# A change to a kernel

A Trainium2 kernel in raw Bass. Each change is traced through the code before it is run; then its result is given, and at the end why.

## The inputs

From the reference program:

~~~python
D_MODEL = 1024
BATCH = 1
SEQ = 512
DEPTH = 1
MIX_WIDTH = D_MODEL
HEAD_DIM = 64
N_HEADS = (MIX_WIDTH // 2) // HEAD_DIM
N_KV_HEADS = 2
ATTN_WIDTH = N_HEADS * HEAD_DIM
KV_WIDTH = N_KV_HEADS * HEAD_DIM
CONV_CH = MIX_WIDTH - ATTN_WIDTH
CONV_GROUPS = CONV_CH // HEAD_DIM
CONV_W = 31
IN_WIDTH = ATTN_WIDTH + 2 * KV_WIDTH + 2 * CONV_CH
Q_BLOCK = 128
GRID_W = 64
ROPE_THETA = 10000.0
ROPE_AXIS_DIM = HEAD_DIM // 2
N_KEYS = 128
N_EXPERTS = N_KEYS * N_KEYS
PEER_HEADS = 8
PEER_DQ = 256
PEER_TOPK = 16
TOKEN_CHUNK = 128
EPS = 1e-6
NORM_EPS = 1e-6
RWKV_HEAD = 64
RWKV_HEADS = D_MODEL // RWKV_HEAD
RWKV_DIM = RWKV_HEADS * RWKV_HEAD
DECAY_LORA = 64
ICLR_LORA = 64
GATE_LORA = 160
GN_EPS = 64e-5
RWKV_SPLIT = (RWKV_DIM, RWKV_DIM, RWKV_DIM, DECAY_LORA, ICLR_LORA, GATE_LORA)
RWKV_COLS = sum(RWKV_SPLIT)
NSA_HEAD = 64
NSA_HEADS = D_MODEL // NSA_HEAD
NSA_GROUPS = 4
NSA_HPG = NSA_HEADS // NSA_GROUPS
NSA_KV = NSA_GROUPS * NSA_HEAD
CMP_BLOCK = 32
SLC_BLOCK = 64
def setup_inputs(seed=0):
    out = dict(first_inputs(seed))
    for name, value in second_inputs(seed + 1).items():
        if name != "x":
            out[name + "_2"] = value
    return out
def setup_inputs(seed=0):
    import zlib
    import numpy as np
    out = dict(_drawn_inputs(seed))
    spreads = {}
    factors = {'q_norm_g': 7.224,
     'k_norm_g': 7.859,
     'conv_ln_b': 3.293,
     'rwkv_ln_b_2': 3.805,
     'cmp_pos_k_2': 8.0,
     'ffn_conv_b_2': 3.555}
    for name, (base, spread) in spreads.items():
        noise = np.random.default_rng([zlib.crc32(name.encode()), seed]).standard_normal(out[name].shape)
        drawn = base * np.exp(spread * noise) if base else spread * noise
        out[name] = __import__('jax').numpy.asarray(drawn.astype(out[name].dtype))
    for name, factor in factors.items():
        out[name] = (out[name] * factor).astype(out[name].dtype)
    return out
~~~

## The kernel

This version passes the check below. Parts that the changes do not touch are left out, as marked.

~~~python
import math
from contextlib import ExitStack
import numpy as np
import concourse.bass as bass
from concourse import mybir
F32 = mybir.dt.float32
BF16 = mybir.dt.bfloat16
U32 = mybir.dt.uint32
ALU = mybir.AluOpType
ACT = mybir.ActivationFunctionType
AX = mybir.AxisListType.X
P = 128
D = 1024
S = 512
NT = S // P
KD = D // P
# ... lines 17 to 19 left out
ATT = NH * HD
QKV = ATT + 2 * NKV * HD
CONV_CH = 512
KC = CONV_CH // P
TAPS = 31
PAD = (TAPS - 1) // 2
GRID_W = 64
# ... lines 27 to 32 stand in the diff
NSA_COLS = 2608
NSA_HEADS, NSA_G = 16, 4
GN_EPS = 64e-5
CMP_BLOCK, CMP_STRIDE = 32, 16
N_CMP = (S - CMP_BLOCK) // CMP_STRIDE + 1
D_FF = 2816
KF = D_FF // P
# ... lines 40 to 54 left out
def pairs(eng, lo, hi, body):
    n = (hi - lo) // 2
    if n > 1:
        with eng.Fori(0, n) as i:
            body(2 * i + lo, lo % 2, i + lo // 2)
            body(2 * i + (lo + 1), (lo + 1) % 2, i + (lo + 1) // 2)
        lo += 2 * n
    for c in range(lo, hi):
        body(c, c % 2, c // 2)
def at(step, least):
    return not isinstance(step, int) or step >= least
class Core:
    def __init__(self, nc, dram, ctx):
        self.nc, self.dram, self.ctx = nc, dram, ctx
        self.ps = ctx.enter_context(nc.psum_tensor("banks", [P, 8, 512], F32))
        self.sems = []
    def sb(self, name, shape, dt=F32):
        return self.ctx.enter_context(self.nc.sbuf_tensor(name, shape, dt))
    def sem(self, name):
        self.sems.append(self.nc.alloc_semaphore(name))
        return self.sems[-1]
# ... lines 76 to 82 left out
def load_constants(k):
    nc = k.nc
    k.cols = k.sb("cols", [P, N_COLUMNS])
    k.ident = k.sb("ident", [P, P])
    k.x = k.sb("x_tokens", [P, NT, D])
    k.xh = k.sb("act_hi", [P, KD, S], BF16)
    k.xl = k.sb("act_lo", [P, KD, S], BF16)
    loaded = k.sem("constants_loaded")
    with nc.Block() as block:
        @block.sync
        def _(sp):
            sp.dma_start(k.x[:], k.dram["x"].rearrange("(t p) d -> p t d", p=P)).then_inc(loaded, 16)
            sp.dma_start(k.cols[:], k.dram["cols"]).then_inc(loaded, 16)
            sp.dma_start(k.ident[:], k.dram["ident"]).then_inc(loaded, 16)
            sp.wait_ge(loaded, 48)
def normalize_to_columns(k, name, gain):
    nc, ps = k.nc, k.ps
    with ExitStack() as stage:
# ... lines 101 to 108 left out
        with nc.Block() as block:
            @block.scalar
            def _(act):
                for t in range(NT):
                    act.activation(xn[:, t, :], k.x[:, t, :], ACT.Square, accum_out=st[:, 0, t:t + 1]).then_inc(squares, 1)
                act.wait_ge(stats, 1)
                act.activation(st[:, 2, :], st[:, 1, :], ACT.Sqrt).then_inc(root, 1)
                for d in range(KD):
                    act.wait_ge(turned, d + 1)
                    act.activation(k.xh[:, d, :], ps[:, d, :], ACT.Copy, scale=k.col(gain, d)).then_inc(hi_done, 1)
# ... lines 119 to 132 left out
            def _(pe):
                for d in range(KD):
                    for t in range(NT):
                        if d == 0:
                            pe.wait_ge(scaled, t + 1)
                        last = pe.transpose(ps[:, d, t * P:(t + 1) * P], xn[:, t, d * P:(d + 1) * P], k.ident[:])
                    last.then_inc(turned, 1)
# ... lines 140 to 146 left out
def stream_product(k, name, runs, kt=KD, acts=None, helper=None, helper_frees=False, helper_waits=None, takes=4):
    nc, ps = k.nc, k.ps
# ... lines 149 to 154 left out
    with ExitStack() as stage:
# ... lines 156 to 167 left out
        taken = k.sem(f"{name}_bank_taken")
# ... lines 169 to 175 left out
        with nc.Block() as block:
            @block.sync
            def _(sp):
                def load(c, slot, turn, r, local):
                    if at(c, 2):
                        sp.wait_ge(lo_done, c + (QS - 2))
                    for a, src in r.source(local):
                        sp.dma_start(raw[:, slot, :, a:a + src.shape[-1]], src).then_inc(landed[slot], 16)
# ... lines 184 to 191 left out
            def _(act):
                def high(c, slot, turn, r, local):
                    if isinstance(c, int) and c == 0:
                        for q, rows in enumerate(quarters):
                            act.wait_ge(first_landed[q], 16 * pieces[0])
                            act.copy(wh[:, 0, rows, 0:r.width], raw[:, 0, rows, 0:r.width]).then_inc(hi_done, 1)
# ... lines 198 to 201 left out
                    act.copy(wh[:, slot, :, 0:r.width], raw[:, slot, :, 0:r.width]).then_inc(hi_done, 1)
                def help_chunk(c, slot, r, local):
                    for j in range(r.ops):
                        act.wait_ge(ready, 4 * c + (j + 1))
                        if helper_waits is not None:
                            helper_waits(act, taken, c, j)
# ... lines 208 to 216 left out
                def step(c, slot, turn, r, local):
                    high(c, slot, turn, r, local)
                    if isinstance(local, int) and local == 0:
                        before = runs[runs.index(r) - 1]
                        help_chunk(c - 1, 1 - slot, before, before.count - 1)
                    else:
                        help_chunk(c - 1, 1 - slot, r, local - 1)
# ... lines 224 to 228 left out
            def _(dve):
                def low(c, slot, r):
                    if isinstance(c, int) and c == 0:
                        for q, rows in enumerate(quarters):
                            dve.wait_ge(hi_done, q + 1)
                            dve.tensor_tensor(wl[:, 0, rows, 0:r.width], raw[:, 0, rows, 0:r.width],
                                              wh[:, 0, rows, 0:r.width], ALU.subtract).then_inc(lo_done, 1)
                        return
                    dve.wait_ge(hi_done, c + QS)
                    dve.tensor_tensor(wl[:, slot, :, 0:r.width], raw[:, slot, :, 0:r.width],
                                      wh[:, slot, :, 0:r.width], ALU.subtract).then_inc(lo_done, 1)
                def take_chunk(c, slot, r, local):
                    for j in range(r.ops):
# ... lines 242 to 246 left out
                        if last is not None:
                            last.then_inc(taken, 1)
                low(0, 0, runs[0])
                for r, s in zip(runs, starts):
                    def step(c, slot, turn, r=r, s=s):
                        low(c, slot, r)
                        take_chunk(c - 1, 1 - slot, r, c - 1 - s)
# ... lines 254 to 260 left out
            def _(pe):
                def rows_of_bank(slot, r, j, rows):
                    xh, xl = acts[j]
# ... lines 264 to 274 left out
                def product(c, slot, turn, r, local):
                    pe.wait_ge(lo_done, c + QS)
                    for j in range(r.ops):
                        if at(c, 2):
                            pe.wait_ge(helped if helper_frees else taken, 4 * c + (j - 7))
# ... lines 280 to 295 left out
def mix_heads_and_conv(k, qkv, ag):
    nc, ps = k.nc, k.ps
    NQK = NH + NKV
    with ExitStack() as stage:
        def sb(name, shape, dt=F32):
            return stage.enter_context(nc.sbuf_tensor(name, shape, dt))
# ... lines 302 to 331 left out
        expd = k.sem("att_exp")
# ... lines 333 to 347 left out
        with nc.Block() as block:
            @block.sync
            def _(sp):
                sp.dma_start(rope[:], k.dram["rope"].rearrange("(t p) c -> p t c", p=P)).then_inc(loaded, 16)
                sp.dma_start(gains[:], k.dram["qk_gains"]).then_inc(loaded, 16)
            @block.gpsimd
            def _(pool):
                pool.memset(hp[:, :, 0:PAD], 0.0)
                pool.memset(hp[:, :, PAD + S:], 0.0).then_inc(padded, 1)
            @block.vector
            def _(dve):
# ... lines 359 to 420 left out
                for c in range(4):
                    dve.wait_ge(att_hi, c + 1)
                    dve.tensor_tensor(k.xl[:, c, :], ps[:, c, :], k.xh[:, c, :], ALU.subtract).then_inc(att_lo, 1)
# ... lines 424 to 431 left out
                for t in range(NT):
                    dve.tensor_scalar(cv[:, t, :], ps[:, 4 + t, :], mv[:, t, 0:1], ln[:, 2, t:t + 1],
                                      ALU.subtract, ALU.mult).then_inc(conv_scaled, 1)
# ... lines 435 to 438 left out
            def _(act):
# ... lines 440 to 446 left out
                for c in range(2):
                    act.copy(kT[:, c, :], ps[:, 4 + c, :]).then_inc(qk_kept, 1)
                def exponent(u):
# ... lines 450 to 453 left out
                    act.activation(prob[:, u % 2, :], ps[:, u % 2, :], ACT.Exp, bias=negmax[:, t, h:h + 1],
                                   accum_out=rowsum[:, t, h:h + 1]).then_inc(expd, 1)
                def keep(u):
                    act.wait_ge(p_turned, u + 1)
                    if u >= 2:
                        act.wait_ge(summed, u - 1)
                    act.copy(probT[:, u % 2], ps[:, 2 + u % 2, :].rearrange("p (s t) -> p s t", t=P)).then_inc(p_kept, 1)
# ... lines 461 to 465 left out
                for c in range(4):
                    act.wait_ge(att_turned, c + 1)
                    act.copy(k.xh[:, c, :], ps[:, c, :]).then_inc(att_hi, 1)
                act.wait_ge(steps, DVE_LN_STEP)
                act.activation(ln[:, 1, :], ln[:, 0, :], ACT.Sqrt).then_inc(conv_root, 1)
                for c in range(KC):
# ... lines 472 to 475 left out
                    act.copy(k.xh[:, 4 + c, :], silu[:, c, :]).then_inc(conv_act, 1)
            @block.tensor
            def _(pe):
# ... lines 479 to 483 left out
                def score(u):
                    t, h = units[u]
                    pe.wait_ge(qk_kept, 6)
                    if u >= 2:
                        pe.wait_ge(expd, u - 1)
                    lo = HD * (h % 2)
                    pe.matmul(ps[:, u % 2, :], qT[lo:lo + HD, h // 2, t * P:(t + 1) * P],
                              kT[lo:lo + HD, h // 4, :], start=True, stop=True).then_inc(scored, 1)
                def turn(u):
                    pe.wait_ge(expd, u + 1)
# ... lines 494 to 498 left out
                def weigh(u):
# ... lines 500 to 508 left out
                score(0)
                for u in range(NU):
                    if u + 1 < NU:
                        score(u + 1)
                    turn(u)
                    if u >= 1:
                        weigh(u - 1)
                weigh(NU - 1)
                pe.wait_ge(normed, NT)
                for c in range(4):
                    for t in range(NT):
                        last = pe.transpose(ps[:, c, t * P:(t + 1) * P], att[:, t, c * P:(c + 1) * P], k.ident[:])
                    last.then_inc(att_turned, 1)
                pe.wait_ge(conv_done, KC * TAPS)
                for t in range(NT):
                    for c in range(KC):
                        last = pe.transpose(ps[:, 4 + t, c * P:(c + 1) * P], cv[:, c, t * P:(t + 1) * P], k.ident[:])
                    last.then_inc(conv_turned, 1)
                pe.wait_ge(conv_scaled, NT)
                for c in range(KC):
                    pe.wait_ge(att_lo, c + 1)
                    for t in range(NT):
                        last = pe.transpose(ps[:, c, t * P:(t + 1) * P], cv[:, t, c * P:(c + 1) * P], k.ident[:])
                    last.then_inc(conv_back, 1)
DVE_LN_STEP = 4 + 4 * NT + NT + NT + 2
def pick_experts(k, pq, sel):
    nc, ps = k.nc, k.ps
    NHH = 2 * PH
    with ExitStack() as stage:
        def sb(name, shape, dt=F32):
            return stage.enter_context(nc.sbuf_tensor(name, shape, dt))
        keys = sb("keys", [P, 2, NKEYS])
        iota16 = sb("iota16", [P, TOPK])
        sc = sb("key_scores", [P, 2, NHH, NKEYS])
        sc2 = sb("key_scores_rest", [P, NHH, NKEYS])
# ... lines 544 to 552 left out
        top = sb("pair_shifted", [P, PH, TOPK])
        ex = sb("pair_exp", [P, 2, PH, TOPK])
        tot = sb("pair_sum", [P, 2, PH])
        out = sb("picked", [P, 2, 3, PH * TOPK])
        loaded = k.sem("pick_loaded")
        scored = k.sem("keys_scored")
        kept = k.sem("keys_kept")
        steps = k.sem("pick_steps")
        sc_read = k.sem("keys_read")
        shifted = k.sem("pair_shifted_ready")
        expd = k.sem("pair_exp_ready")
# ... lines 564 to 595 stand in the diff
                    act.wait_ge(scored, t + 1)
                    if t >= 2:
# ... lines 598 to 616 stand in the diff
                def best_of(n, values, rest, best_v, best_i, turn):
                    def each(f):
                        for m in range(n):
                            last = f(m)
                        return last
                    turn(each(lambda m: dve.max(best_v[:, m, 0:8], values(m))))
                    each(lambda m: dve.max_index(best_i[:, m, 0:8], best_v[:, m, 0:8], values(m)))
# ... lines 624 to 626 left out
                def tile(t, slot, turn_no):
# ... lines 628 to 633 left out
                    dve.wait_ge(kept, t + 1)
# ... lines 635 to 641 left out
                    if at(t, 1):
                        dve.wait_ge(expd, t)
                    dve.tensor_tensor(top[:], best[:], best[:, :, 0:1].to_broadcast([P, PH, TOPK]),
                                      ALU.subtract).then_inc(shifted, 1)
# ... lines 646 to 649 left out
                    if at(t, 2):
                        dve.wait_ge(taken, t - 1)
# ... lines 652 to 660 left out
                    dve.wait_ge(expd, t + 1)
                    link(dve.tensor_reduce(tot[:, 0, :], ex[:, slot], AX, ALU.add))
                    link(dve.reciprocal(tot[:, 1, :], tot[:, 0, :]))
                    dve.tensor_tensor(out[:, slot, 2, :].rearrange("p (h k) -> p h k", k=TOPK), ex[:, slot],
# ... lines 665 to 669 left out
def spread_gates(k, sel):
    nc, ps = k.nc, k.ps
    NB = 8
    QUADS = TCH // 4
    with ExitStack() as stage:
        iota = stage.enter_context(nc.sbuf_tensor("iota", [P, NKEYS], F32))
        first = stage.enter_context(nc.sbuf_tensor("one_hot_first", [P, 2, NB, NKEYS], F32))
        second = stage.enter_context(nc.sbuf_tensor("one_hot_second", [P, 2, NB, NKEYS], F32))
# ... lines 678 to 684 left out
        kept = k.sem("quads_kept")
        stored = [k.sem(f"piece_stored{s}") for s in range(2)]
        with nc.Block() as block:
            @block.sync
            def _(sp):
                sp.dma_start(iota[:], k.dram["iota"]).then_inc(loaded, 16)
                def store(c, slot, turn):
                    sp.wait_ge(kept, QUADS * c + QUADS)
# ... lines 693 to 695 left out
                for s in range(2):
                    sp.wait_ge(stored[s], 16 * (S // TCH // 2))
            @block.vector
            def _(dve):
                dve.wait_ge(loaded, 16)
                row = iota[:].unsqueeze(1).to_broadcast([P, NB, NKEYS])
                def hot(which, i):
                    return sel[:, which, bass.ds(NB * i, NB)].unsqueeze(2).to_broadcast([P, NB, NKEYS])
                def batch(i, slot, turn):
                    if at(i, 2):
                        dve.wait_ge(gates_on, i - 1)
                    dve.tensor_tensor(second[:, slot], row, hot(1, i), ALU.is_equal).then_inc(second_hot, 1)
                    if at(i, 2):
# ... lines 709 to 712 left out
                pairs(dve, 2, S // NB, batch)
            @block.gpsimd
            def _(pool):
                for i in range(S // NB):
                    slot = i % 2
                    pool.wait_ge(second_hot, i + 1)
                    if i >= 2:
                        pool.wait_ge(spread, NB * (i - 1))
                    pool.tensor_tensor(gated[:, slot], second[:, slot],
                                       sel[:, 2, NB * i:NB * (i + 1)].unsqueeze(2).to_broadcast([P, NB, NKEYS]),
                                       ALU.mult).then_inc(gates_on, 1)
            @block.tensor
            def _(pe):
                def four_banks(i):
                    for b in range(8):
                        if at(i, 1):
                            pe.wait_ge(kept, 8 * i + (b - 7))
# ... lines 730 to 740 left out
            def _(act):
                def piece(c, slot, turn):
                    if at(c, 2):
                        act.wait_ge(stored[slot], 16 * turn)
                    for q in range(QUADS):
                        act.wait_ge(spread, TCH * c + (4 * q + 4))
                        act.copy(tab[:, slot, :, 4 * q:4 * q + 4].rearrange("p i t -> p t i"),
                                 ps[:, q % 8, :].rearrange("p (t i) -> p t i", i=NKEYS)).then_inc(kept, 1)
                piece(0, 0, 0)
                piece(1, 1, 0)
                pairs(act, 2, S // TCH, piece)
# ... lines 752 to 757 stand in the diff
        u_raw = sb("u_raw", [P, GROUP, KD, P])
        v_raw = sb("v_raw", [P, GROUP, D])
        uh = sb("u_hi", [P, 2, KD, P], BF16)
        ul = sb("u_lo", [P, 2, KD, P], BF16)
        vh = sb("v_hi", [P, 2, GROUP, D], BF16)
# ... lines 763 to 774 stand in the diff
        v_lo = k.sem("v_lo_done")
        h_ready = k.sem("h_ready")
        ge_done = k.sem("gelu_done")
        g_done = k.sem("gated_f32")
        w_hi = k.sem("gated_hi_done")
        w_lo = k.sem("gated_lo_done")
# ... lines 781 to 787 stand in the diff
            @block.gpsimd
            def _(pool):
# ... lines 790 to 802 stand in the diff
                                     ).then_inc(v_landed[j], 16)
                        if j == 0:
                            if at(g, 2):
                                sp.wait_ge(g_done, GROUP * g - GROUP)
# ... lines 807 to 815 stand in the diff
                    if is_past(i):
                        return
                    act.wait_ge(u_landed[j % GROUP], 16 * g + 16)
# ... lines 819 to 840 stand in the diff
                    if is_past(i):
                        return
                    dve.wait_ge(u_hi, i + 1)
                    dve.tensor_tensor(ul[:, j % 2], u_raw[:, j % GROUP], uh[:, j % 2], ALU.subtract).then_inc(u_lo, 1)
                def add_out(g):
# ... lines 846 to 863 stand in the diff
                        if j == 0 and at(g, 2):
                            dve.wait_ge(o_ready, 8 * g - 8)
                        dve.tensor_copy(wh[:, slot, j, :], gh[:, j % 2, :]).then_inc(w_hi, 1)
                        dve.wait_ge(w_hi, i + 1)
                        dve.tensor_tensor(wl[:, slot, j, :], gh[:, j % 2, :], wh[:, slot, j, :], ALU.subtract).then_inc(w_lo, 1)
# ... lines 869 to 890 stand in the diff
                                m = pe.matmul(ps[:, j, :], u[:, j % 2, d, :], x[:, d, :],
                                              start=(d == 0 and n == 0), stop=(d == KD - 1 and n == 2))
                        m.then_inc(h_ready, 1)
                def weigh(g, slot):
                    pe.wait_ge(w_lo, GROUP * g + GROUP)
                    for d in range(KD):
                        if at(g, 1) or d >= 4:
                            pe.wait_ge(o_added, 8 * g + (d - 3))
                        cols = slice(d * P, (d + 1) * P)
                        for j in range(GROUP):
                            for n, (v, w) in enumerate(((vh, wh), (vh, wl), (vl, wh))):
# ... lines 902 to 913 stand in the diff
    turned = k.sem("acc_turned")
    with nc.Block() as block:
        @block.tensor
        def _(pe):
            for t in range(NT):
                for h in range(2):
                    for c in range(4):
                        last = pe.transpose(ps[:, 2 * t + h, c * P:(c + 1) * P],
                                            acc[:, 4 * h + c, t * P:(t + 1) * P], k.ident[:])
                    last.then_inc(turned, 1)
        @block.vector
        def _(dve):
            for t in range(NT):
                for h in range(2):
                    dve.wait_ge(turned, 2 * t + h + 1)
                    cols = slice(h * 512, (h + 1) * 512)
                    dve.tensor_tensor(k.x[:, t, cols], ps[:, 2 * t + h, :], k.x[:, t, cols], ALU.add)
# ... lines 931 to 940 left out
            def _(sp):
                sp.dma_start(rows[:], k.dram[gain].unsqueeze(0).to_broadcast([P, D])).then_inc(loaded, 16)
            @block.scalar
            def _(act):
                for t in range(NT):
                    act.activation(tmp[:, t, :], src[:, t, :], ACT.Square, accum_out=st[:, 0, t:t + 1]).then_inc(squares, 1)
                act.wait_ge(steps, 1)
                act.activation(st[:, 2, :], st[:, 1, :], ACT.Sqrt).then_inc(root, 1)
# ... lines 949 to 1001 left out
def rwkv_projection(k, z):
# ... lines 1003 to 1005 left out
    with ExitStack() as stage:
        shifted = stage.enter_context(nc.sbuf_tensor("z_shifted", [P, 2, S + 1], F32))
# ... lines 1008 to 1010 left out
            def _(dve):
                dve.memset(shifted[:, :, 0:1], 0.0)
                dve.tensor_scalar(rest, k.cols[:, mu:mu + RZ], -1.0, 1.0, ALU.mult, ALU.add).then_inc(made, 1)
                ka = COLUMN_AT["rwkv_k_a_2"]
                dve.tensor_scalar(k.one_less[:, RZ:RZ + KD], k.cols[:, ka:ka + KD], -1.0, 1.0, ALU.mult, ALU.add)
# ... lines 1016 to 1029 left out
        def waits(act, taken, c, j):
            if at(c, 1) or j >= 2:
                act.wait_ge(taken, 4 * c + (j - 1))
        w = k.dram["w_in_2"]
        full = Chunks(6, 512, True, weight_columns(w, 0, 512), take)
        last = Chunks(1, RW_COLS - 3072, True, weight_columns(w, 3072, RW_COLS - 3072), take_last, ops=3)
        full.helper, last.helper = helper, helper_last
# ... lines 1037 to 1040 left out
        def _(act):
            act.activation(z[0:64, 24, :], z[0:64, 24, :], ACT.Tanh)
            act.activation(z[:, 25, :], z[:, 25, :], ACT.Sigmoid)
            act.activation(z[0:32, 26, :], z[0:32, 26, :], ACT.Sigmoid)
# ... lines 1045 to 1087 left out
    def wait(self, part, engine, j, name, before=0):
# ... lines 1089 to 1092 left out
    turn(0, 0, invert=True, chain=False, prepare=True)
# ... lines 1094 to 1096 left out
def rwkv_heads(k, z, oh, ol):
    nc, ps = k.nc, k.ps
# ... lines 1099 to 1101 left out
    with ExitStack() as stage:
        def sb(name, shape, dt=F32):
            return stage.enter_context(nc.sbuf_tensor(name, shape, dt))
# ... lines 1105 to 1156 left out
        with nc.Block() as block:
            @block.sync
            def _(sp):
# ... lines 1160 to 1169 left out
                sp.wait_ge(sems["chain", "tensor"], len(names) * KD)
# ... lines 1171 to 1173 left out
            def _(pool):
                pool.memset(ones[:], 1.0)
                pool.memset(fac2[:], 1.0)
                pool.memset(G2[0], 0.0).then_inc(cleared, 1)
                pool.wait_ge(spilled, 16)
                pool.memset(G2[1], 0.0).then_inc(cleared, 1)
            @block.vector
            def _(dve):
# ... lines 1182 to 1235 left out
                early = {1: square_root_argument, 3: decay_sums, 4: key_rate, 5: unit_keys, 6: keys_and_rates}
# ... lines 1237 to 1375 left out
            def _(act):
# ... lines 1377 to 1408 left out
                early = {1: weights, 2: decay_in, 3: rate, 4: root, 5: decays}
# ... lines 1410 to 1505 left out
            def _(pe):
# ... lines 1507 to 1524 left out
                early = {1: decay_in, 2: rate_in, 3: norm, 4: gate}
# ... lines 1526 to 1682 left out
def nsa_compress(k, ckv, kc, vblk):
    nc, ps = k.nc, k.ps
    with ExitStack() as stage:
        def sb(name, shape):
            return stage.enter_context(nc.sbuf_tensor(name, shape, F32))
# ... lines 1688 to 1695 left out
        loaded, cleared, summed, biased, hidden, spread, second, kept = [
# ... lines 1697 to 1699 left out
            def _(sp):
                sp.dma_start(pos[:], k.dram["cmp_pos"]).then_inc(loaded, 16)
                for n, name in enumerate(("cmp_w1_k", "cmp_w1_v")):
                    sp.dma_start(w1[:, n], k.dram[name].rearrange("(j p) h -> p j h", p=P)).then_inc(landed[n], 16)
                for n, name in enumerate(("cmp_w2_k", "cmp_w2_v")):
                    for half in range(2):
                        sp.dma_start(w2[:, n, half, :], k.dram[name]).then_inc(loaded, 16)
            @block.gpsimd
            def _(pool):
                pool.memset(hid[:], 0.0)
                pool.memset(vblk[:], 0.0).then_inc(cleared, 1)
# ... lines 1711 to 1747 left out
            def _(act):
                act.wait_ge(cleared, 1)
                for n in range(2):
                    act.wait_ge(biased, n + 1)
                    act.activation(hid[:, n, :, 0:N_CMP], ps[:, n, 0:NSA_G * N_CMP].rearrange("p (g n) -> p g n", g=NSA_G),
                                   ACT.Gelu_apprx_tanh, bias=bias[:, n:n + 1]).then_inc(hidden, 1)
def nsa_compressed_attention(k, q, kc, vblk, gl, gates, ob):
    nc, ps = k.nc, k.ps
    H = NSA_HEADS
    with ExitStack() as stage:
        def sb(name, shape):
            return stage.enter_context(nc.sbuf_tensor(name, shape, F32))
        tabs = sb("cmp_tables", [P, NT, 2, S])
        sc = sb("cmp_scores", [P, 2, H, 32])
        ex = sb("cmp_exp", [P, 2, H, 32])
        st = sb("cmp_stats", [P, 4, H])
        pT = sb("cmp_prob_t", [P, 2, NSA_G, P])
        loaded, scored, steps, shifted, expd, weighted, turned, kept, out = [
# ... lines 1766 to 1768 left out
        with nc.Block() as block:
            @block.sync
            def _(sp):
                sp.dma_start(tabs[:], k.dram["cmp_tables"]).then_inc(loaded, 16)
            @block.tensor
            def _(pe):
                def score(t):
# ... lines 1776 to 1837 left out
            def _(act):
                act.activation(gates[:], gl[:], ACT.Sigmoid).then_inc(gated, 1)
                for t in range(NT):
# ... lines 1841 to 1843 left out
                    act.activation(ex[:, t % 2], sc[:, t % 2], ACT.Exp).then_inc(expd, 1)
# ... lines 1845 to 1847 left out
                    act.copy(pT[:, t % 2], ps[:, 4, :].rearrange("p (g t) -> p g t", t=P)).then_inc(kept, 1)
def nsa_causal_attention(k, q, ks, kw, v2, gates, ob):
    nc, ps = k.nc, k.ps
    H = NSA_HEADS
    units = [(t, g, h, b) for t in range(NT) for g in range(2) for h in range(8) for b in range(2)]
    NU = len(units)
    with ExitStack() as stage:
        def sb(name, shape):
            return stage.enter_context(nc.sbuf_tensor(name, shape, F32))
# ... lines 1857 to 1868 left out
        loaded, biased, scored, shifted, expd, turned, kept, summed, steps, merged = [
            k.sem(f"nsa_{s}") for s in ("loaded", "biased", "scored", "shifted", "expd", "turned", "kept", "summed", "steps", "merged")]
# ... lines 1871 to 1873 left out
        with nc.Block() as block:
            @block.sync
            def _(sp):
                sp.dma_start(dist[:], k.dram["distance"]).then_inc(loaded, 16)
            @block.tensor
            def _(pe):
                def score(u):
                    t, g, h, b = units[u]
                    head = 8 * g + h
                    if u >= 2:
                        pe.wait_ge(shifted, u - 1)
# ... lines 1885 to 1888 left out
                def turn(u):
                    t = units[u][0]
                    pe.wait_ge(expd, u + 1)
# ... lines 1892 to 1896 left out
                def weigh(u):
# ... lines 1898 to 1919 left out
            def _(act):
                def exponent(u):
                    t, g, h, b = units[u]
                    gi = 2 * t + g
                    act.wait_ge(shifted, u + 1)
# ... lines 1925 to 1928 left out
                    act.activation(prob[:, u % 2, 0:keys(t)], sc[:, u % 2, 0:keys(t)], ACT.Exp, bias=mx[:, u % 2, 0:1],
                                   scale=-1.0, accum_out=tot[:, gi % 2, b, h:h + 1]).then_inc(expd, 1)
                def keep(u):
                    t = units[u][0]
                    act.wait_ge(turned, u + 1)
                    if u >= 2:
                        act.wait_ge(summed, u - 1)
                    act.copy(pTh[:, u % 2, 0:t + 1, :], ps[:, 2 + u % 2, 0:keys(t)].rearrange("p (s t) -> p s t", t=P)
                             ).then_inc(kept, 1)
                act.copy(vh[:], v2[:]).then_inc(v_high, 1)
# ... lines 1939 to 1944 left out
            def _(dve):
# ... lines 1946 to 1973 left out
                dve.tensor_tensor(vl[:], v2[:], vh[:], ALU.subtract).then_inc(v_low, 1)
                def keep_low(u):
                    t = units[u][0]
                    dve.wait_ge(kept, u + 1)
                    if u >= 2:
                        dve.wait_ge(summed, u - 1)
                    dve.tensor_tensor(pTl[:, u % 2, 0:t + 1, :], ps[:, 2 + u % 2, 0:keys(t)].rearrange("p (s t) -> p s t", t=P),
                                      pTh[:, u % 2, 0:t + 1, :], ALU.subtract).then_inc(kept_low, 1)
                for u, (t, g, h, b) in enumerate(units):
                    if u >= 2:
                        dve.wait_ge(expd, u - 1)
                    dve.wait_ge(scored, u + 1)
                    n = keys(t)
                    dve.tensor_tensor_reduce(sc[:, u % 2, 0:n], ps[:, u % 2, 0:n],
                                             bias[:, 8 * g + h, S - n:], -1.0, 3.0e38, ALU.add, ALU.min,
                                             mx[:, u % 2, 0:1]).then_inc(shifted, 1)
# ... lines 1990 to 1995 left out
def tokens_to_parts(k, name, src, hi, lo):
    nc, ps = k.nc, k.ps
    turned, high = k.sem(f"{name}_turned"), k.sem(f"{name}_high")
    with nc.Block() as block:
        @block.tensor
        def _(pe):
            for d in range(KD):
                for t in range(NT):
                    last = pe.transpose(ps[:, d, t * P:(t + 1) * P], src[:, t, d * P:(d + 1) * P], k.ident[:])
                last.then_inc(turned, 1)
        @block.scalar
        def _(act):
            for d in range(KD):
                act.wait_ge(turned, d + 1)
                act.copy(hi[:, d, :], ps[:, d, :]).then_inc(high, 1)
        @block.vector
        def _(dve):
            for d in range(KD):
                dve.wait_ge(high, d + 1)
                dve.tensor_tensor(lo[:, d, :], ps[:, d, :], hi[:, d, :], ALU.subtract)
def merge_branches(k, oa, ob, mh, ml):
    nc = k.nc
    with ExitStack() as stage:
# ... lines 2019 to 2030 left out
        def waits(act, taken, c, j):
            if j == 0 and at(c, 1):
                act.wait_ge(taken, c)
# ... lines 2034 to 2048 left out
def feed_forward(k, ph, pl):
    nc = k.nc
    with ExitStack() as stage:
# ... lines 2052 to 2059 left out
            def _(dve):
                dve.memset(zin[:, :, 0:2], 0.0)
# ... lines 2062 to 2067 left out
        def waits(act, taken, c, j):
            if j < 2 and at(c, 1):
                act.wait_ge(taken, 4 * c + (j - 3))
            if j >= 2:
                act.wait_ge(taken, 4 * c + (j - 1))
# ... lines 2073 to 2097 left out
def block_two(k):
    nc = k.nc
    normalize_to_columns(k, "mix_pre", "norm_mix_pre_2")
    with ExitStack() as mixing:
        def sb(name, shape, dt=F32, stage=mixing):
            return stage.enter_context(nc.sbuf_tensor(name, shape, dt))
# ... lines 2104 to 2193 left out
def lay_out(inputs):
# ... lines 2195 to 2199 left out
    arrays = {
# ... lines 2201 to 2204 left out
        "u": f["peer_u"].reshape(NKEYS, NKEYS, KD, P).transpose(1, 3, 2, 0),
        "v": f["peer_v"].reshape(NKEYS, NKEYS, D),
# ... lines 2207 to 2212 left out
def shape_tables():
# ... lines 2214 to 2219 left out
    return {
        "rope": np.concatenate([cos, sin], axis=1).astype(np.float32),
        "ident": np.eye(P, dtype=np.float32),
# ... lines 2223 to 2239 left out
        def _(sp):
            sp.dma_start(k.dram["out"].rearrange("(t p) d -> p t d", p=P), k.x[:]).then_inc(stored, 16)
            sp.wait_ge(stored, 16)
def kernel(**inputs):
    import concourse.bacc as bacc
    from concourse.bass_utils import run_bass_kernel_spmd
    nc = bacc.Bacc("TRN2", target_bir_lowering=False, num_devices=1)
    arrays = lay_out(inputs)
# ... lines 2248 to 2253 stand in the diff
    result = run_bass_kernel_spmd(nc, [{f"in_{n}": a for n, a in arrays.items()}], core_ids=[0])
    return result.results[0]["out"].reshape(1, S, D)
~~~

## The check

Each version is built for the chip and then run in the instruction-level simulator with its race detector on. The run must end, and the outputs must be finite and agree with the reference within bounds. A version can fail by a data race, a semaphore race, a deadlock, NaN or inf, wrong values, a read of memory that it has not written, or a refusal by the build. The simulator fills memory that was never written with NaN and refuses most reads of bytes that still belong to an earlier tile.

## Change 1, to the kernel above

~~~diff
--- before.py
+++ after.py
@@ -27,6 +27,7 @@
 ROPE_THETA = 10000.0
 PH, TOPK, NKEYS = 8, 16, 128
 GROUP = 4
+EARLY = 36
 TCH = 64
 RH = 16
 RW_COLS = 3360
@@ -564,32 +565,78 @@
         picked = k.sem("picked_ready")
         turned = k.sem("picked_turned")
         taken = k.sem("picked_taken")
+        PER_TILE = EARLY // NT
+        u_raw = sb("early_u_raw", [P, 4, KD, P])
+        uh = sb("early_u_hi", [P, 2, KD, P], BF16)
+        ul = sb("early_u_lo", [P, 2, KD, P], BF16)
+        ge = sb("early_gelu_columns", [P, 4, S])
+        u_landed = [k.sem(f"early_u_landed{n}") for n in range(4)]
+        ge_stored = [k.sem(f"early_gelu_stored{n}") for n in range(4)]
+        u_hi = k.sem("early_u_hi_done")
+        u_lo = k.sem("early_u_lo_done")
+        h_ready = k.sem("early_h_ready")
+        ge_done = k.sem("early_gelu_done")
         with nc.Block() as block:
             @block.sync
             def _(sp):
                 sp.dma_start(keys[:], k.dram["keys"].rearrange("h p n -> p h n")).then_inc(loaded, 16)
                 sp.dma_start(iota16[:], k.dram["iota"][:, 0:TOPK]).then_inc(loaded, 16)
+                def load(i):
+                    if i >= 4:
+                        sp.wait_ge(u_lo, i - 3)
+                    sp.dma_start(u_raw[:, i % 4], k.dram["u"][i:i + 1].rearrange("i p c n -> p (i c) n")
+                                 ).then_inc(u_landed[i % 4], 16)
+                for i in range(4):
+                    load(i)
+                for i in range(EARLY):
+                    sp.wait_ge(ge_done, i + 1)
+                    sp.dma_start(k.dram["early_gelu"][:, i, :], ge[:, i % 4, :]).then_inc(ge_stored[i % 4], 16)
+                    if i + 4 < EARLY:
+                        load(i + 4)
+                for n in range(4):
+                    sp.wait_ge(ge_stored[n], 16 * (EARLY // 4))
+            @block.gpsimd
+            def _(pool):
+                for i in range(EARLY):
+                    pool.wait_ge(u_hi, i + 1)
+                    if i >= 2:
+                        pool.wait_ge(h_ready, i - 1)
+                    pool.tensor_tensor(ul[:, i % 2], u_raw[:, i % 4], uh[:, i % 2], ALU.subtract).then_inc(u_lo, 1)
             @block.tensor
             def _(pe):
                 pe.wait_ge(loaded, 32)
                 def score(t):
+                    if t >= 1:
+                        pe.wait_ge(kept, t)
                     if t >= 2:
                         pe.wait_ge(taken, t - 1)
                     for hh in range(NHH):
-                        last = pe.matmul(ps[:, 4 * (t % 2) + hh // 4, (hh % 4) * P:(hh % 4 + 1) * P],
+                        last = pe.matmul(ps[:, hh // 4, (hh % 4) * P:(hh % 4 + 1) * P],
                                          pq[:, hh, t * P:(t + 1) * P], keys[:, hh % 2, :], start=True, stop=True)
                     last.then_inc(scored, 1)
                 def turn(t):
                     pe.wait_ge(picked, t + 1)
+                    if t + 1 < NT:
+                        pe.wait_ge(kept, t + 2)
                     for n in range(3):
-                        last = pe.transpose(ps[:, 4 * (t % 2), n * P:(n + 1) * P], out[:, t % 2, n, :], k.ident[:])
+                        last = pe.transpose(ps[:, 0, n * P:(n + 1) * P], out[:, t % 2, n, :], k.ident[:])
                     last.then_inc(turned, 1)
+                def column(i):
+                    pe.wait_ge(u_lo, i + 1)
+                    if i >= 4:
+                        pe.wait_ge(ge_done, i - 3)
+                    for d in range(KD):
+                        for n, (u, x) in enumerate(((uh, k.xh), (uh, k.xl), (ul, k.xh))):
+                            m = pe.matmul(ps[:, 4 + i % 4, :], u[:, i % 2, d, :], x[:, d, :],
+                                          start=(d == 0 and n == 0), stop=(d == KD - 1 and n == 2))
+                    m.then_inc(h_ready, 1)
                 score(0)
-                score(1)
                 for t in range(NT):
+                    for n in range(PER_TILE):
+                        column(PER_TILE * t + n)
+                        if n == 3 and t + 1 < NT:
+                            score(t + 1)
                     turn(t)
-                    if t + 2 < NT:
-                        score(t + 2)
             @block.scalar
             def _(act):
                 def keep(t):
@@ -598,19 +645,35 @@
                         act.wait_ge(sc_read, t - 1)
                     for b in range(4):
                         last = act.copy(sc[:, t % 2, 4 * b:4 * b + 4, :],
-                                        ps[:, 4 * (t % 2) + b, :].rearrange("p (h n) -> p h n", n=NKEYS))
+                                        ps[:, b, :].rearrange("p (h n) -> p h n", n=NKEYS))
                     last.then_inc(kept, 1)
+                def u_high(i):
+                    if i >= EARLY:
+                        return
+                    act.wait_ge(u_landed[i % 4], 16 * (i // 4 + 1))
+                    if i >= 2:
+                        act.wait_ge(h_ready, i - 1)
+                    act.copy(uh[:, i % 2], u_raw[:, i % 4]).then_inc(u_hi, 1)
+                def gelu(i):
+                    act.wait_ge(h_ready, i + 1)
+                    if i >= 4:
+                        act.wait_ge(ge_stored[i % 4], 16 * (i // 4))
+                    act.activation(ge[:, i % 4, :], ps[:, 4 + i % 4, :], ACT.Gelu_apprx_tanh).then_inc(ge_done, 1)
                 keep(0)
+                u_high(0)
+                u_high(1)
                 for t in range(NT):
-                    if t + 1 < 2:
-                        keep(t + 1)
-                    act.wait_ge(shifted, t + 1)
-                    act.activation(ex[:, t % 2], top[:], ACT.Exp).then_inc(expd, 1)
+                    for n in range(PER_TILE):
+                        gelu(PER_TILE * t + n)
+                        u_high(PER_TILE * t + n + 2)
+                        if n == 3 and t + 1 < NT:
+                            keep(t + 1)
+                        if n == PER_TILE - 3:
+                            act.wait_ge(shifted, t + 1)
+                            act.activation(ex[:, t % 2], top[:], ACT.Exp).then_inc(expd, 1)
                     act.wait_ge(turned, t + 1)
                     act.copy(sel[:, :, t * P:(t + 1) * P],
-                             ps[:, 4 * (t % 2), 0:3 * P].rearrange("p (n t) -> p n t", t=P)).then_inc(taken, 1)
-                    if 2 <= t + 2 < NT:
-                        keep(t + 2)
+                             ps[:, 0, 0:3 * P].rearrange("p (n t) -> p n t", t=P)).then_inc(taken, 1)
             @block.vector
             def _(dve):
                 dve.wait_ge(loaded, 32)
@@ -752,6 +815,7 @@
 def run_experts(k, acc):
     nc, ps = k.nc, k.ps
     NG = NKEYS // GROUP
+    G0 = EARLY // GROUP
     with ExitStack() as stage:
         def sb(name, shape, dt=F32):
             return stage.enter_context(nc.sbuf_tensor(name, shape, dt))
@@ -763,12 +827,14 @@
         vl = sb("v_lo", [P, 2, GROUP, D], BF16)
         gate = sb("gate_group", [P, 2, S // TCH, GROUP, TCH])
         ge = sb("gelu", [P, 2, S])
+        ge_in = sb("gelu_early_group", [P, 2, GROUP, S])
         gh = sb("gated", [P, 2, S])
         wh = sb("gated_hi", [P, 2, GROUP, S], BF16)
         wl = sb("gated_lo", [P, 2, GROUP, S], BF16)
         u_landed = [k.sem(f"u_landed{j}") for j in range(GROUP)]
         v_landed = [k.sem(f"v_landed{j}") for j in range(GROUP)]
         g_landed = [k.sem(f"g_landed{s}") for s in range(2)]
+        ge_landed = [k.sem(f"gelu_landed{s}") for s in range(2)]
         u_hi = k.sem("u_hi_done")
         u_lo = k.sem("u_lo_done")
         v_hi = k.sem("v_hi_done")
@@ -781,7 +847,7 @@
         o_ready = k.sem("out_ready")
         o_added = k.sem("out_added")
         zeroed = k.sem("acc_zeroed")
-        N = NKEYS
+        N = NKEYS - EARLY
         def is_past(i):
             return isinstance(i, int) and i >= N
         with nc.Block() as block:
@@ -790,13 +856,15 @@
                 pool.memset(acc[:], 0.0).then_inc(zeroed, 1)
             @block.sync
             def _(sp):
-                def load(g, slot, turn):
+                def load_u(g, j):
+                    sp.dma_start(u_raw[:, j], k.dram["u"][bass.ds(GROUP * g + j, 1)].rearrange("i p c n -> p (i c) n")
+                                 ).then_inc(u_landed[j], 16)
+                def load(g, slot, turn, early):
                     for j in range(GROUP):
                         i = GROUP * g + j
-                        if at(g, 1):
-                            sp.wait_ge(u_lo, i - (GROUP - 1))
-                        sp.dma_start(u_raw[:, j], k.dram["u"][bass.ds(i, 1)].rearrange("i p c n -> p (i c) n")
-                                     ).then_inc(u_landed[j], 16)
+                        if not early and not (isinstance(g, int) and g == G0):
+                            sp.wait_ge(u_lo, i - (GROUP - 1 + EARLY))
+                            load_u(g, j)
                         if at(g, 1):
                             sp.wait_ge(v_lo, i - (GROUP - 1))
                         sp.dma_start(v_raw[:, j], k.dram["v"][:, bass.ds(i, 1), :].rearrange("p i d -> p (i d)")
@@ -807,9 +875,16 @@
                             sp.dma_start(gate[:, slot].rearrange("p c i t -> p c (i t)"),
                                          k.dram["gates"][:, :, bass.ds(GROUP * g, GROUP), :].rearrange("c p i t -> p c (i t)")
                                          ).then_inc(g_landed[slot], 16)
-                load(0, 0, 0)
-                load(1, 1, 0)
-                pairs(sp, 2, NG, load)
+                            if early:
+                                sp.dma_start(ge_in[:, slot], k.dram["early_gelu"][:, bass.ds(GROUP * g, GROUP), :]
+                                             ).then_inc(ge_landed[slot], 16)
+                load(0, 0, 0, True)
+                load(1, 1, 0, True)
+                for j in range(GROUP):
+                    load_u(G0, j)
+                pairs(sp, 2, G0, lambda g, slot, turn: load(g, slot, turn, True))
+                load(G0, G0 % 2, G0 // 2, False)
+                pairs(sp, G0 + 1, NG, lambda g, slot, turn: load(g, slot, turn, False))
             @block.scalar
             def _(act):
                 def u_high(i, j, g):
@@ -819,22 +894,26 @@
                     if at(i, 2):
                         act.wait_ge(h_ready, i - 1)
                     act.copy(uh[:, j % 2], u_raw[:, j % GROUP]).then_inc(u_hi, 1)
-                def group(g, slot, turn):
+                def group(g, slot, turn, early):
                     for j in range(GROUP):
-                        i = GROUP * g + j
-                        act.wait_ge(h_ready, i + 1)
-                        if at(i, 2):
-                            act.wait_ge(g_done, i - 1)
-                        act.activation(ge[:, j % 2, :], ps[:, j, :], ACT.Gelu_apprx_tanh).then_inc(ge_done, 1)
-                        u_high(i + 2, j + 2, g + (1 if j + 2 >= GROUP else 0))
+                        if not early:
+                            i = GROUP * g + (j - EARLY)
+                            act.wait_ge(h_ready, i + 1)
+                            if at(i, 2):
+                                act.wait_ge(g_done, GROUP * g + (j - 1))
+                            act.activation(ge[:, j % 2, :], ps[:, j, :], ACT.Gelu_apprx_tanh).then_inc(ge_done, 1)
+                            u_high(i + 2, j + 2, g - G0 + (1 if j + 2 >= GROUP else 0))
                         act.wait_ge(v_landed[j], 16 * g + 16)
                         if j == 0 and at(g, 2):
                             act.wait_ge(o_ready, 8 * g - 8)
                         act.copy(vh[:, slot, j, :], v_raw[:, j, :]).then_inc(v_hi, 1)
                 u_high(0, 0, 0)
                 u_high(1, 1, 0)
-                group(0, 0, 0)
-                pairs(act, 1, NG, group)
+                for g in range(2):
+                    group(g, g, 0, True)
+                pairs(act, 2, G0, lambda g, slot, turn: group(g, slot, turn, True))
+                group(G0, G0 % 2, G0 // 2, False)
+                pairs(act, G0 + 1, NG, lambda g, slot, turn: group(g, slot, turn, False))
             @block.vector
             def _(dve):
                 def u_low(i, j):
@@ -846,18 +925,22 @@
                     for d in range(KD):
                         dve.wait_ge(o_ready, 8 * g + (d + 1))
                         dve.tensor_tensor(acc[:, d, :], ps[:, 4 + d % 4, :], acc[:, d, :], ALU.add).then_inc(o_added, 1)
-                def group(g, slot, turn):
+                def group(g, slot, turn, early):
                     for j in range(GROUP):
                         i = GROUP * g + j
                         if j == 0:
                             dve.wait_ge(g_landed[slot], 16 * turn + 16)
-                        dve.wait_ge(ge_done, i + 1)
+                        if early and j == 0:
+                            dve.wait_ge(ge_landed[slot], 16 * turn + 16)
+                        if not early:
+                            dve.wait_ge(ge_done, i - (EARLY - 1))
                         if at(i, 2):
                             dve.wait_ge(w_lo, i - 1)
                         dve.tensor_tensor(gh[:, j % 2, :].rearrange("p (c t) -> p c t", t=TCH),
-                                          ge[:, j % 2, :].rearrange("p (c t) -> p c t", t=TCH),
+                                          (ge_in[:, slot, j, :] if early else ge[:, j % 2, :]).rearrange("p (c t) -> p c t", t=TCH),
                                           gate[:, slot, :, j, :], ALU.mult).then_inc(g_done, 1)
-                        u_low(i + 2, j + 2)
+                        if not early:
+                            u_low(i - (EARLY - 2), j + 2)
                         dve.wait_ge(v_hi, i + 1)
                         dve.tensor_tensor(vl[:, slot, j, :], v_raw[:, j, :], vh[:, slot, j, :], ALU.subtract).then_inc(v_lo, 1)
                         dve.wait_ge(g_done, i + 1)
@@ -869,22 +952,25 @@
                 dve.wait_ge(zeroed, 1)
                 u_low(0, 0)
                 u_low(1, 1)
-                group(0, 0, 0)
-                def step(g, slot, turn):
-                    group(g, slot, turn)
+                group(0, 0, 0, True)
+                def step(g, slot, turn, early):
+                    group(g, slot, turn, early)
                     if at(g, 2):
                         dve.wait_ge(o_added, 8 * g - 8)
                     add_out(g - 1)
-                pairs(dve, 1, NG, step)
+                step(1, 1, 0, True)
+                pairs(dve, 2, G0, lambda g, slot, turn: step(g, slot, turn, True))
+                step(G0, G0 % 2, G0 // 2, False)
+                pairs(dve, G0 + 1, NG, lambda g, slot, turn: step(g, slot, turn, False))
                 dve.wait_ge(o_added, 8 * (NG - 1))
                 add_out(NG - 1)
             @block.tensor
             def _(pe):
                 def score(g, slot):
                     for j in range(GROUP):
-                        i = GROUP * g + j
+                        i = GROUP * g + (j - EARLY)
                         pe.wait_ge(u_lo, i + 1)
-                        if at(g, 1):
+                        if at(g, G0 + 1):
                             pe.wait_ge(ge_done, i - (GROUP - 1))
                         for d in range(KD):
                             for n, (u, x) in enumerate(((uh, k.xh), (uh, k.xl), (ul, k.xh))):
@@ -902,12 +988,13 @@
                                 m = pe.matmul(ps[:, 4 + d % 4, :], v[:, slot, j, cols], w[:, slot, j, :],
                                               start=(j == 0 and n == 0), stop=(j == GROUP - 1 and n == 2))
                         m.then_inc(o_ready, 1)
-                score(0, 0)
+                weigh(0, 0)
+                pairs(pe, 1, G0 - 1, lambda g, slot, turn: weigh(g, slot))
                 def step(g, slot, turn):
                     score(g, slot)
                     weigh(g - 1, 1 - slot)
-                step(1, 1, 0)
-                pairs(pe, 2, NG, step)
+                step(G0, G0 % 2, G0 // 2)
+                pairs(pe, G0 + 1, NG, step)
                 weigh(NG - 1, (NG - 1) % 2)
 def add_columns(k, acc):
     nc, ps = k.nc, k.ps
@@ -2248,6 +2335,7 @@
     dram = {n: nc.dram_tensor(f"in_{n}", a.shape, mybir.dt.from_np(a.dtype), kind="ExternalInput").ap()
             for n, a in arrays.items()}
     dram["gates"] = nc.dram_tensor("gate_tables", (S // TCH, NKEYS, NKEYS, TCH), F32, kind="Internal").ap()
+    dram["early_gelu"] = nc.dram_tensor("early_gelu", (P, EARLY, S), F32, kind="Internal").ap()
     dram["kept_x"] = nc.dram_tensor("kept_x", (S, D), F32, kind="Internal").ap()
     dram["out"] = nc.dram_tensor("out", (S, D), F32, kind="ExternalOutput").ap()
     build(nc, dram)
~~~

### Trace

1. Hunks in order.
- `EARLY = 36`: gives `PER_TILE` 9, `G0` 9, `N` 92; `NG` is 32.
- `pick_experts`: new tiles `u_raw`, `uh`, `ul`, `ge`; semaphores `u_landed[0..3]`, `ge_stored[0..3]`, `u_hi`, `u_lo`, `h_ready`, `ge_done`. SP loads `u[i]` and stores `ge` to DRAM `early_gelu`. Pool writes `ul`. Scores move to banks 0–3, `turn` to bank 0, `column` uses banks 4–7.
- ACT there: `keep` reads banks 0–3; `u_high` and `gelu` are added; `Exp` moves to n = 6; `sel` is copied from bank 0.
- `run_experts`: `G0`, tile `ge_in`, semaphores `ge_landed`, new `N`.
- SP: `load_u` is split off; early groups load no `u` but load `ge_in`; new issue order.
- ACT and DVE `group`: early form; counts shifted by `EARLY`.
- PE: `score` index shifted; groups 0–7 only weigh.
- `kernel`: internal tensor `early_gelu`, shape (128, 36, 512).

2. Banks 0–3 in `pick_experts`. `score(t+1)` is issued after `column(9t+3)`. It waits `kept >= t+1` (keep(t) has read the banks) and, from score(2), `taken >= t`. score(2) needs taken 1, the copy after turn(0); score(3) needs taken 2. `turn(t)` overwrites bank 0 and waits `kept >= t+2`, so keep(t+1) has read it.
Does turn(3) overwrite bank 0 before the copy of turn(2) reads it? It has no `taken >= 3` wait. It waits `picked >= 4`; the printed DVE lines wait `dve.wait_ge(expd, t + 1)` = 4 before writing `out[:, slot, 2, :]`. The fourth `Exp` stands on ACT after the tile-2 `sel` copy, and the Trainium skill's PSUM page gives ScalarE a strict FIFO queue. The `picked` increment itself is in left-out lines. The order here is indirect.

3. Early columns, buffer reuse.
- `load(4)` waits `u_lo >= 1`: Pool has read slot 0, after `u_hi >= 1`.
- `u_high(2)` waits `h_ready >= 1`: column(0) is done with `uh[:, 0]`, and it had waited `u_lo >= 1`, which covers Pool's read.
- Pool at i = 2 waits `h_ready >= 1` before rewriting `ul[:, 0]`.
- `column(4)` waits `ge_done >= 1` before reusing bank 4.
- `gelu(4)` waits `ge_stored[0] >= 16`; `gelu(35)` waits `ge_stored[3] >= 128`, the eight stores 3..31.
- The closing waits are 16·9 = 144, nine stores per slot.
- `u_high(35)` waits `u_landed[3] >= 144`, nine loads.
Each DMA semaphore has one transfer in flight: the next is issued only after a count that follows the wait on the previous.

4. Progress in `pick_experts`. SP issues load(i+4) after `ge_done >= i+1`. ACT's `u_high(i+2)` follows gelu(i) and needs load(i+2), issued after gelu(i−2). At n = 6 ACT issues `u_high(9t+8)` before `act.wait_ge(shifted, t + 1)`, so column(9t+8) is fed. `shifted` needs `kept >= t+1`, given in the previous tile. `turn(t)` needs expd t+1 (n = 6) and keep(t+1) (n = 3), both ahead of `act.wait_ge(turned, t + 1)`. keep(2) waits `sc_read >= 1`, from DVE tile 0. The printed waits form no cycle in this stage.

5. Operands and space. Pool's `tensor_tensor` has SBUF operands only, fp32 minus bf16 into bf16; on mixed dtypes for that engine the Trainium skill does not say. `gelu` reads PSUM on ACT, which is legal. Growth is 32 KiB per partition in `pick_experts` (16 + 4 + 4 + 8) and 16 KiB for `ge_in`. The printed tiles of `run_experts` with `x`, `xh`, `xl` and an `acc` of [P, 8, 512] fp32 come to 176 KiB. The other live tiles, and the handling of the 14 added semaphores, are in left-out lines, so neither total can be formed.

6. Start of `run_experts`, SP. The order is now:
`load(0, 0, 0, True)`, `load(1, 1, 0, True)`, then `for j in range(GROUP): load_u(G0, j)`.
With `early` true, `load` skips `load_u`. For g = 0 it issues four `v` loads, the gates and `ge_in` without waits. For g = 1, j = 0, i = 4: `if at(g, 1): sp.wait_ge(v_lo, i - (GROUP - 1))` is `v_lo >= 1`. SP stands at this wait with no `u` load issued, so `u_landed[0]` is 0. Who gives `v_lo` its first increment?

7. Start of ACT. Its first call is `u_high(0, 0, 0)`. `is_past(0)` is false (0 < 92), so it runs `act.wait_ge(u_landed[j % GROUP], 16 * g + 16)`: `u_landed[0] >= 16`. This is the `u_landed0` semaphore of `run_experts`, distinct from `early_u_landed0`. Its only incrementer is `load_u`. The copy `act.copy(vh[:, slot, j, :], ...).then_inc(v_hi, 1)` lies in `group(0, 0, 0, True)`, behind this wait. `u_hi` and `v_hi` stay 0.

8. Start of DVE. After `zeroed` it runs `u_low(0, 0)`: `dve.wait_ge(u_hi, i + 1)` = 1. The only increment of `v_lo` is in `group`, after `u_low(0, 0)`, `u_low(1, 1)` and `dve.wait_ge(v_hi, i + 1)`.
The chain: SP waits `v_lo >= 1`; DVE gives it only after `u_hi >= 1`; ACT gives that only after `u_landed[0] >= 16`; SP gives that only through `load_u(9, 0)`, which is issued after the wait SP stands at. In the earlier code `load(0, 0, 0)` issued `u` 0..3 before any wait, and the `early` test removes those loads. PE's `weigh(0, 0)` waits `w_lo >= 4` and stops too. The cycle is closed and holds on every schedule.

9. Remaining places, briefly.
- `ge_in[:, slot]` is reloaded under `sp.wait_ge(g_done, GROUP * g - GROUP)`: g = 2 waits 4, all reads of group 0.
- `ge_landed`: g = 8, slot 0, turn 4 waits 80, five loads. `early_gelu` rows 0..35 are all written and waited at 144 in the earlier block.
- `load(9, ..., False)` skips `u`, which was preloaded. g = 10, j = 0 waits `u_lo >= 40 − 39 = 1`.
- ACT g = 9, j = 2: `u_high(4, 4, 1)` waits `u_landed[0] >= 32`, the load of group 10; `g_done >= 37` frees `ge[:, 0]`, read as item 36.
- DVE i = 36 waits `ge_done >= 1` and calls `u_low(2, 2)`; i = 126 gives 92, which is past `N`.
- PE weighs 0, then 1..7, then 8 inside `step(9)`, and ends with weigh(31). `score(10)` j = 0 waits `ge_done >= 1`.
These counts agree with each other, but the run does not reach them.

10. Weighing. `pick_experts` runs first; its weakest order is turn(3) on bank 0 (step 2), held through `expd` and ACT's queue order, so a race report there is possible but not likely. A refusal over space, semaphores or Pool's dtypes cannot be derived from the printed lines. The cycle of steps 6–8 among SP, DVE and ACT is certain, at the very start of `run_experts`. The forecast is a deadlock with SP at `v_lo >= 1` and ACT at `u_landed[0] >= 16`.

Verdict before the run: it deadlocks (chance of passing: 2 in 100).

### Result

The version deadlocked.

~~~text
DeadlockException: Deadlock detected!
simulate(): machine quiescent with 52 timeline(s) still parked — deadlock:
  core 0 I-5581: parked on SemWait { wait: SyncWait { sync_type: semaphore, id: 216, ant_name: Some("v_lo_done"), wait_mode: sem_ge_imm, wait_value: Some(1), wait_reg: None }, receive_overhead_ns: 0 }
  core 0 I-5902: parked on SemWait { wait: SyncWait { sync_type: semaphore, id: 201, ant_name: Some("u_landed0"), wait_mode: sem_ge_imm, wait_value: Some(16), wait_reg: None }, receive_overhead_ns: 8 }
  core 0 I-6157: parked on SemWait { wait: SyncWait { sync_type: semaphore, id: 213, ant_name: Some("u_hi_done"), wait_mode: sem_ge_imm, wait_value: Some(1), wait_reg: None }, receive_overhead_ns: 7 }
[cut]
~~~

## Trying a fix

Steps 6–8 found it: `v_lo_done` at 1 is SP, `u_landed0` at 16 ACT, `u_hi_done` at 1 DVE; the rest is cut. `load_u` must precede `load(1, ...)`. Step 9's `is_past` claim fails: 22 looped groups leave no integer group 31, so ACT and DVE need it peeled.

~~~diff
--- before.py
+++ after.py
@@ -880,7 +880,7 @@
                                              ).then_inc(ge_landed[slot], 16)
                 load(0, 0, 0, True)
-                load(1, 1, 0, True)
                 for j in range(GROUP):
                     load_u(G0, j)
+                load(1, 1, 0, True)
                 pairs(sp, 2, G0, lambda g, slot, turn: load(g, slot, turn, True))
                 load(G0, G0 % 2, G0 // 2, False)
@@ -914,5 +914,6 @@
                 pairs(act, 2, G0, lambda g, slot, turn: group(g, slot, turn, True))
                 group(G0, G0 % 2, G0 // 2, False)
-                pairs(act, G0 + 1, NG, lambda g, slot, turn: group(g, slot, turn, False))
+                pairs(act, G0 + 1, NG - 1, lambda g, slot, turn: group(g, slot, turn, False))
+                group(NG - 1, (NG - 1) % 2, (NG - 1) // 2, False)
             @block.vector
             def _(dve):
@@ -962,5 +963,6 @@
                 pairs(dve, 2, G0, lambda g, slot, turn: step(g, slot, turn, True))
                 step(G0, G0 % 2, G0 // 2, False)
-                pairs(dve, G0 + 1, NG, lambda g, slot, turn: step(g, slot, turn, False))
+                pairs(dve, G0 + 1, NG - 1, lambda g, slot, turn: step(g, slot, turn, False))
+                step(NG - 1, (NG - 1) % 2, (NG - 1) // 2, False)
                 dve.wait_ge(o_added, 8 * (NG - 1))
                 add_out(NG - 1)
~~~

SP now issues the four `u` loads of group 9 before its first wait, so ACT and DVE can start. With group 31 peeled, items 92 and 93 are integers and `is_past` skips them; otherwise ACT would want `u_landed[0]` at 384 from 23 loads, which give 368. The peeled calls keep slot 1 and turn 15. The remaining risk is a race or wrong value in groups that no run has reached; the recounted waits show none. Chance of passing: 90 in 100.

The patched version passed the check.

The run confirms that SP, ACT and DVE get past their first waits and that the last group ends; the patched version was not run on a chip. The patch cures both faults and adds no wait. All early groups stay. On ACT and DVE the loop now covers groups 10..29, and groups 30 and 31 both stand outside `Fori`: group 30 is the odd one that `pairs` leaves over. The code shows another place for the first: `group(0, 0, 0, True)` ahead of `u_high(0, 0, 0)` and `u_low(0, 0)`. No run tested the peeling or the moved loads alone.

## Why change 1 failed

The rule comes from the code: a wait never passes when an increment that it needs depends on an instruction behind it on the same stream. Before the change, `load(0, 0, 0)` issued `u` 0..3 ahead of any wait.

The second rule is in `is_past`: it skips only a Python integer, so as this code is written the last group has to stand outside `Fori` on ACT and DVE. Before the change, `pairs(act, 1, NG, group)` and DVE's `pairs(dve, 1, NG, step)` covered 31 groups, and the odd one left over, group 31, came as an integer.

A chip would hang as well: the Trainium skill's "Debugging Trainium Hangs" names unsatisfiable semaphore waits as a cause of hangs (chip not run).

The trace in hindsight. Steps 6 to 8 decided it and hold. Step 9 is false in one place: it takes item 92 as skipped by `is_past` and says that the counts agree. It missed that `pairs` from `G0 + 1` to `NG` puts all 22 groups, 10..31, inside `Fori`. By the code this is a second deadlock, which the failing run did not reach; DVE's `u_low` for item 92 would also have waited `u_hi >= 93`. The patched version peels group `NG - 1` on ACT and DVE.

Step 2 rested on the left-out `picked` increment, step 4 on the left-out `sc_read` and DVE lines, step 5 on unprinted tiles. The results settle these for the checker: the build accepted the space, the 14 semaphores and Pool's mixed dtypes, and the run got through `pick_experts` without a race report on bank 0. The patched version then ran all of `run_experts`, with step 9's other counts in force, and passed.

To carry over. When a change removes or moves the first loads of a stage in raw Bass, list each engine's first wait and check that the instruction incrementing it is issued ahead of any wait that depends on an instruction behind that first wait. When a change moves either end of a `pairs` range, check that a group which relies on an integer index still falls outside `Fori`.
